# Semaphore counts re-based by one in the post-norm, feed-forward, projection and output-projection handshakes

A Trainium2 kernel in raw Bass, reviewed for correctness before it was run.

## The reference

~~~python
import math
import jax, jax.numpy as jnp
from jax import lax
import numpy as np
D_MODEL = 1024
BATCH = 1
SEQ = 512
DEPTH = 2
DEC_BATCH = 8
DEC_SEQ = 16
PAST_LEN = 512
CHUNK = 64
D_MIX = D_MODEL
H_A = 8
HEAD_DIM = 64
N_KV = 2
GROUP = H_A // N_KV
H_IDX = 8
D_IDX = 64
TOPK_MAX = 256
Q_BLOCK = 128
NUM_BUCKETS = 32
MAX_DISTANCE = 128
H_B = 4
DK_B = 64
DV_B = 64
C_CONV = 256
CONV_W = 31
D_FF = 2816
EPS = 1e-6
WIDTH_A = H_A * HEAD_DIM
WIDTH_B = H_B * DV_B
WIDTH_C = C_CONV
SPLIT_SIZES = (H_A * HEAD_DIM, N_KV * HEAD_DIM, N_KV * HEAD_DIM, H_IDX * D_IDX, D_IDX, H_IDX,
               H_B * DK_B, H_B * DK_B, H_B * DV_B, H_B * DV_B, 2 * C_CONV)
D_IN = sum(SPLIT_SIZES)
SPLIT_POINTS = tuple(int(v) for v in np.cumsum(SPLIT_SIZES)[:-1])
kernel_name = "hybrid_stream_dsa_hgrn2_conv_step"
def rms_norm(x, g):
    xf = x.astype(jnp.float32)
    y = xf * lax.rsqrt(jnp.mean(xf * xf, axis=-1, keepdims=True) + EPS)
    return (y * g.astype(jnp.float32)).astype(x.dtype)
def layer_norm(x, g, b):
    xf = x.astype(jnp.float32)
    mu = jnp.mean(xf, axis=-1, keepdims=True)
    xc = xf - mu
    y = xc * lax.rsqrt(jnp.mean(xc * xc, axis=-1, keepdims=True) + EPS)
    return (y * g.astype(jnp.float32) + b.astype(jnp.float32)).astype(x.dtype)
def half_ffn(x, norms, w_gu, w_down):
    h = rms_norm(x, norms[0])
    g, u = jnp.split(h @ w_gu, 2, axis=-1)
    return x + 0.5 * rms_norm((jax.nn.silu(g) * u) @ w_down, norms[1])
def t5_bucket(rel):
    half = NUM_BUCKETS // 2
    max_exact = half // 2
    n = jnp.abs(rel)
    big = max_exact + (jnp.log(jnp.maximum(n, 1).astype(jnp.float32) / max_exact)
                       / math.log(MAX_DISTANCE / max_exact) * (half - max_exact)).astype(jnp.int32)
    big = jnp.minimum(big, half - 1)
    return jnp.where(rel > 0, half, 0) + jnp.where(n < max_exact, n, big)
def dsa_block(q, qi, wi, k, v, ki, q_pos, topk, rel_bias):
    B, Q = q.shape[:2]
    L = k.shape[1]
    idx_logits = jnp.einsum('bqhd,bld->bqhl', qi, ki)
    score = jnp.einsum('bqh,bqhl->bql', wi, jax.nn.relu(idx_logits)).astype(jnp.float32)
    k_pos = jnp.arange(L, dtype=jnp.int32)
    admissible = (k_pos[None, :] // CHUNK) <= (q_pos[:, None] // CHUNK)
    score = jnp.where(admissible[None], score, -jnp.inf)
    _, idx = lax.top_k(score, topk)
    gather = jax.vmap(lambda a, i: a[i])
    k_sel = gather(k, idx)
    v_sel = gather(v, idx)
    valid = (idx // CHUNK) <= (q_pos[None, :, None] // CHUNK)
    bias = rel_bias[t5_bucket(idx - q_pos[None, :, None])].astype(jnp.float32)
    bias = jnp.transpose(bias.reshape(B, Q, topk, N_KV, GROUP), (0, 1, 3, 4, 2))
    s = jnp.einsum('bqhgd,bqjhd->bqhgj', q, k_sel).astype(jnp.float32) * (HEAD_DIM ** -0.5) + bias
    s = jnp.where(valid[:, :, None, None, :], s, -jnp.inf)
    p = jax.nn.softmax(s, axis=-1).astype(v.dtype)
    o = jnp.einsum('bqhgj,bqjhd->bqhgd', p, v_sel)
    return o.reshape(B, Q, WIDTH_A)
def dsa_prompt(q, qi, wi, k, v, ki, rel_bias):
    B, L = q.shape[:2]
    nb = L // Q_BLOCK
    topk = min(TOPK_MAX, L // 4)
    blk = lambda a: jnp.moveaxis(a.reshape(B, nb, Q_BLOCK, *a.shape[2:]), 1, 0)
    pos = jnp.arange(L, dtype=jnp.int32).reshape(nb, Q_BLOCK)
    o = lax.map(lambda xs: dsa_block(xs[0], xs[1], xs[2], k, v, ki, xs[3], topk, rel_bias),
                (blk(q), blk(qi), blk(wi), pos))
    return jnp.moveaxis(o, 0, 1).reshape(B, L, WIDTH_A)
def hgrn_inputs(q_b, f_b, i_b, lb):
    B, L = q_b.shape[:2]
    q = jax.nn.silu(q_b.astype(jnp.float32)).reshape(B, L, H_B, DK_B)
    z = f_b.astype(jnp.float32).reshape(B, L, H_B, DK_B)
    lb = lb.reshape(H_B, DK_B)
    log_f = jnp.logaddexp(jnp.log(lb), jnp.log1p(-lb) + jax.nn.log_sigmoid(z))
    k = (1.0 - lb) * jax.nn.sigmoid(-z)
    i = i_b.astype(jnp.float32).reshape(B, L, H_B, DV_B)
    return q, log_f, k, i
def hgrn_chunk(S, q, log_f, k, i):
    L = q.shape[1]
    A = jnp.cumsum(log_f, axis=1)
    causal = jnp.tril(jnp.ones((L, L), dtype=bool))
    diff = A[:, :, None] - A[:, None, :]
    decay = jnp.exp(jnp.where(causal[None, :, :, None, None], diff, -jnp.inf))
    scores = jnp.einsum('bihk,bijhk,bjhk->bhij', q, decay, k)
    o = (jnp.einsum('bhij,bjhv->bihv', scores, i)
         + jnp.einsum('bihk,bhkv->bihv', q * jnp.exp(A), S))
    A_last = A[:, -1]
    S_new = (jnp.exp(A_last)[..., None] * S
             + jnp.einsum('bjhk,bjhv->bhkv', jnp.exp(A_last[:, None] - A) * k, i))
    return S_new, o
def hgrn_prompt(q, log_f, k, i):
    B, L = q.shape[:2]
    nc = L // CHUNK
    to_chunks = lambda a: jnp.moveaxis(a.reshape(B, nc, CHUNK, *a.shape[2:]), 1, 0)
    S0 = jnp.zeros((B, H_B, DK_B, DV_B), jnp.float32)
    S, o = lax.scan(lambda S, xs: hgrn_chunk(S, *xs), S0,
                    (to_chunks(q), to_chunks(log_f), to_chunks(k), to_chunks(i)))
    return S, jnp.moveaxis(o, 0, 1).reshape(B, L, H_B, DV_B)
def hgrn_output(o, g_b, gnorm, dtype):
    B, L = o.shape[:2]
    on = o * lax.rsqrt(jnp.mean(o * o, axis=-1, keepdims=True) + EPS) * gnorm.astype(jnp.float32)
    out = on * jax.nn.silu(g_b.astype(jnp.float32).reshape(B, L, H_B, DV_B))
    return out.reshape(B, L, WIDTH_B).astype(dtype)
def conformer_conv(glu, buf, conv_w, conv_b, ln_g, ln_b):
    a, gate = jnp.split(glu, 2, axis=-1)
    u = a * jax.nn.sigmoid(gate)
    u_pad = jnp.concatenate([buf.astype(u.dtype), u], axis=1)
    y = lax.conv_general_dilated(u_pad, conv_w[:, None, :].astype(u.dtype), window_strides=(1,),
                                 padding='VALID', dimension_numbers=('NWC', 'WIO', 'NWC'),
                                 feature_group_count=C_CONV) + conv_b
    y = jax.nn.silu(layer_norm(y, ln_g, ln_b))
    return y, u_pad[:, -(CONV_W - 1):]
def token_mixer(h, past, w_in, w_out, rel_bias, lb, gnorm, conv_w, conv_b, ln_g, ln_b):
    B, L, _ = h.shape
    (q_a, k_a, v_a, qi, ki, wi, q_b, f_b, i_b, g_b, glu) = jnp.split(h @ w_in, SPLIT_POINTS, axis=-1)
    q_a = q_a.reshape(B, L, N_KV, GROUP, HEAD_DIM)
    k_a = k_a.reshape(B, L, N_KV, HEAD_DIM)
    v_a = v_a.reshape(B, L, N_KV, HEAD_DIM)
    qi = qi.reshape(B, L, H_IDX, D_IDX)
    wi = wi * (H_IDX ** -0.5)
    qb, log_f, kb, ib = hgrn_inputs(q_b, f_b, i_b, lb)
    if past is None:
        o_a = dsa_prompt(q_a, qi, wi, k_a, v_a, ki, rel_bias)
        S_new, o_b = hgrn_prompt(qb, log_f, kb, ib)
        buf = jnp.zeros((B, CONV_W - 1, C_CONV), h.dtype)
    else:
        k_c, v_c, ki_c, S0, buf = past
        k_all = jnp.concatenate([k_c.astype(k_a.dtype), k_a], axis=1)
        v_all = jnp.concatenate([v_c.astype(v_a.dtype), v_a], axis=1)
        ki_all = jnp.concatenate([ki_c.astype(ki.dtype), ki], axis=1)
        q_pos = k_c.shape[1] + jnp.arange(L, dtype=jnp.int32)
        topk = min(TOPK_MAX, k_all.shape[1] // 4)
        o_a = dsa_block(q_a, qi, wi, k_all, v_all, ki_all, q_pos, topk, rel_bias)
        S_new, o_b = hgrn_chunk(S0.astype(jnp.float32), qb, log_f, kb, ib)
    o_b = hgrn_output(o_b, g_b, gnorm, h.dtype)
    o_c, buf_new = conformer_conv(glu, buf, conv_w, conv_b, ln_g, ln_b)
    mix = jnp.concatenate([o_a.astype(h.dtype), o_b, o_c.astype(h.dtype)], axis=-1) @ w_out
    return mix, (k_a, v_a, ki, S_new.astype(h.dtype), buf_new)
def trunk_layer(x, past, norm_ffn1, ffn1_w_gate_up, ffn1_w_down, norm_mix, w_in, w_out, rel_bias, lb, gnorm,
                conv_w, conv_b, conv_ln_g, conv_ln_b, norm_ffn2, ffn2_w_gate_up, ffn2_w_down):
    x = half_ffn(x, norm_ffn1, ffn1_w_gate_up, ffn1_w_down)
    m, st = token_mixer(rms_norm(x, norm_mix[0]), past, w_in, w_out, rel_bias, lb, gnorm,
                        conv_w, conv_b, conv_ln_g, conv_ln_b)
    x = x + rms_norm(m, norm_mix[1])
    x = half_ffn(x, norm_ffn2, ffn2_w_gate_up, ffn2_w_down)
    return x, st
def setup_inputs(seed: int = 0) -> dict:
    key = jax.random.key(seed)
    ks = jax.random.split(key, 32)
    f32 = jnp.float32
    nrm = lambda k, shape, scale: jax.random.normal(k, shape, f32) * scale
    gain = lambda k, shape: 1.0 + 0.05 * jax.random.normal(k, shape, f32)
    return {
        "x_prompt": nrm(ks[0], (BATCH, SEQ, D_MODEL), 1.0),
        "x_sample": nrm(ks[1], (DEC_BATCH, DEC_SEQ, D_MODEL), 1.0),
        "cache_attn_k": nrm(ks[2], (DEPTH, DEC_BATCH, PAST_LEN, N_KV, HEAD_DIM), 1.0),
        "cache_attn_v": nrm(ks[3], (DEPTH, DEC_BATCH, PAST_LEN, N_KV, HEAD_DIM), 1.0),
        "cache_idx_k": nrm(ks[4], (DEPTH, DEC_BATCH, PAST_LEN, D_IDX), 1.0),
        "state_hgrn": nrm(ks[5], (DEPTH, DEC_BATCH, H_B, DK_B, DV_B), 0.5),
        "state_conv": nrm(ks[6], (DEPTH, DEC_BATCH, CONV_W - 1, C_CONV), 0.5),
        "norm_ffn1": gain(ks[7], (DEPTH, 2, D_MODEL)),
        "ffn1_w_gate_up": nrm(ks[8], (DEPTH, D_MODEL, 2 * D_FF), D_MODEL ** -0.5),
        "ffn1_w_down": nrm(ks[9], (DEPTH, D_FF, D_MODEL), D_FF ** -0.5),
        "norm_mix": gain(ks[10], (DEPTH, 2, D_MODEL)),
        "w_in": nrm(ks[11], (DEPTH, D_MODEL, D_IN), D_MODEL ** -0.5),
        "w_out": nrm(ks[12], (DEPTH, D_MIX, D_MODEL), D_MIX ** -0.5),
        "rel_bias": nrm(ks[13], (NUM_BUCKETS, H_A), 0.5),
        "hgrn_lb_logits": nrm(ks[14], (DEPTH, H_B * DK_B), 1.0),
        "hgrn_gnorm": gain(ks[15], (DEPTH, DV_B)),
        "conv_w": nrm(ks[16], (DEPTH, CONV_W, C_CONV), CONV_W ** -0.5),
        "conv_b": nrm(ks[17], (DEPTH, C_CONV), 0.02),
        "conv_ln_g": gain(ks[18], (DEPTH, C_CONV)),
        "conv_ln_b": nrm(ks[19], (DEPTH, C_CONV), 0.02),
        "norm_ffn2": gain(ks[20], (DEPTH, 2, D_MODEL)),
        "ffn2_w_gate_up": nrm(ks[21], (DEPTH, D_MODEL, 2 * D_FF), D_MODEL ** -0.5),
        "ffn2_w_down": nrm(ks[22], (DEPTH, D_FF, D_MODEL), D_FF ** -0.5),
    }
def reference(x_prompt, x_sample, cache_attn_k, cache_attn_v, cache_idx_k, state_hgrn, state_conv,
              norm_ffn1, ffn1_w_gate_up, ffn1_w_down, norm_mix, w_in, w_out, rel_bias,
              hgrn_lb_logits, hgrn_gnorm, conv_w, conv_b, conv_ln_g, conv_ln_b,
              norm_ffn2, ffn2_w_gate_up, ffn2_w_down):
    p_lb = jax.nn.softmax(hgrn_lb_logits.astype(jnp.float32), axis=0)
    lb_all = jnp.cumsum(p_lb, axis=0)
    lb_all = lb_all - lb_all[0]
    xp, xs = x_prompt, x_sample
    st_prompt = ([], [], [], [], [])
    st_sample = ([], [], [], [], [])
    for l in range(DEPTH):
        params = (norm_ffn1[l], ffn1_w_gate_up[l], ffn1_w_down[l], norm_mix[l], w_in[l], w_out[l], rel_bias,
                  lb_all[l], hgrn_gnorm[l], conv_w[l], conv_b[l], conv_ln_g[l], conv_ln_b[l],
                  norm_ffn2[l], ffn2_w_gate_up[l], ffn2_w_down[l])
        xp, sp = trunk_layer(xp, None, *params)
        past = (cache_attn_k[l], cache_attn_v[l], cache_idx_k[l], state_hgrn[l], state_conv[l])
        xs, ss = trunk_layer(xs, past, *params)
        for j in range(5):
            st_prompt[j].append(sp[j])
            st_sample[j].append(ss[j])
    k_p, v_p, ki_p, s_p, c_p = [jnp.stack(a, axis=0) for a in st_prompt]
    k_s, v_s, ki_s, s_s, c_s = [jnp.stack(a, axis=0) for a in st_sample]
    return (xp, xs, k_p, v_p, ki_p, s_p, c_p, k_s, v_s, ki_s, s_s, c_s)
_drawn_inputs = setup_inputs
def setup_inputs(seed=0):
    import zlib
    import numpy as np
    out = dict(_drawn_inputs(seed))
    spreads = {}
    factors = {'conv_ln_b': 2.763}
    for name, (base, spread) in spreads.items():
        noise = np.random.default_rng([zlib.crc32(name.encode()), seed]).standard_normal(out[name].shape)
        drawn = base * np.exp(spread * noise) if base else spread * noise
        out[name] = __import__('jax').numpy.asarray(drawn.astype(out[name].dtype))
    for name, factor in factors.items():
        out[name] = (out[name] * factor).astype(out[name].dtype)
    return out
~~~

## The kernel before

This version passed the check below.

Parts that the change does not touch are left out, as marked.

~~~python
from contextlib import ExitStack
import concourse.bass as bass
from concourse import mybir
F32 = mybir.dt.float32
I32 = mybir.dt.int32
ALU = mybir.AluOpType
ACT = mybir.ActivationFunctionType
DEPTH, D, DFF = 2, 1024, 2816
SEQ, NS, LS, PAST = 512, 8, 16, 512
TOK = SEQ + NS * LS
HALF = TOK // 2
KD = D // 128
KF = DFF // 128
CHUNK = 64
EPS = 1e-6
NEW = SEQ // 128
TAPS = 31
QI, KI, KA, VA, IB, QA, QB, FB, GB, CA, CG = 0, 4, 5, 6, 7, 9, 13, 15, 17, 19, 21
NPROJ = 23
TOPK_P, TOPK_S = SEQ // 4, (PAST + LS) // 4
LALL = PAST + LS
TAKEN = -3.0e38
BARRED = -1.0e30
MASKED = float(2.0 ** 100)
WI_SCALE = 8 ** -0.5
REL0 = PAST + LS - 1
NREL = 656
P_GAIN = {"ffn1": (0, 8), "mix": (16, 24), "ffn2": (32, 40)}
P_TAP, P_CB, P_LNG, P_LNB, P_GN = 48, 48 + 2 * TAPS, 50 + 2 * TAPS, 52 + 2 * TAPS, 54 + 2 * TAPS
NPAR = P_GN + 1
C_ID, C_BLK, C_WSEL, C_ROW, C_HEAD, C_BM = 0, 128, 256, 1280, 2304, 2432
NCONST = 2440
def build(nc, ins, outs):
    stack = ExitStack()
    with stack:
        def sb(name, shape, dt=F32):
            return stack.enter_context(nc.sbuf_tensor(name, shape, dt))
        all_sems = []
        def sem(name):
            s = stack.enter_context(nc.semaphore(name))
            all_sems.append(s)
            return s
        x = sb("x", [128, KD, TOK])
        h = sb("h", [128, KD, TOK])
# ... lines 45 to 54 left out
        ps = stack.enter_context(nc.psum_tensor("ps", [128, 8, 512], F32))
        mix = h
        act_t, proj = big, big
        ident = cst[:, C_ID:C_ID + 128]
# ... lines 59 to 63 left out
        class Carve:
            def __init__(self, at=0):
                self.at = at
            def __call__(self, *shape):
# ... lines 68 to 73 left out
                if len(shape) == 1:
                    return v
                names = "abcd"[:len(shape)]
                return v.rearrange(f"p ({' '.join(names)}) -> p {' '.join(names)}",
                                   **dict(zip(names, shape)))
        carve = Carve()
        y = carve(KD, TOK)
        dw = carve(2, KF, 128)
        sqb = carve(2, TOK)
        ssum = carve(TOK)
        rs = carve(TOK)
        sg = carve(2, TOK)
        def halves(view):
            return view.rearrange("p (a n) -> p a n", a=2)
        gw_in = [sem(f"gw_in{j}") for j in range(2)]
        dw_in = [sem(f"dw_in{j}") for j in range(2)]
        stored = sem("stored")
        par_in = sem("par_in")
        const_in, table_ready, table_out, toep_in, ones_ready = (
            sem("const_in"), sem("table_ready"), sem("table_out"), sem("toep_in"), sem("ones_ready"))
        lb_step, table_mm, x_in, lb_exp = sem("lb_step"), sem("table_mm"), sem("x_in"), sem("lb_exp")
        t_rel = arena[0:32, 0:8]
        t_hot = arena[0:32, 8:8 + NREL]
# ... lines 97 to 111 left out
                sp.dma_start(toep[:], bass.AP(tensor=table.tensor, offset=REL0 - (SEQ - 128),
                                              ap=[[NREL - 1, 128], [128 * NREL, 8], [1, 512]])).then_inc(toep_in, 16)
                for hd in range(8):
                    sp.dma_start(toeps[16 * hd:16 * hd + 16, :],
                                 bass.AP(tensor=table.tensor, offset=hd * 128 * NREL + REL0 - PAST,
                                         ap=[[NREL - 1, 16], [1, LALL]])).then_inc(toep_in, 16)
                sp.wait_ge(toep_in, 16 * 9)
                sp.wait_ge(x_in, 16)
            @block.tensor
            def _(pe):
                pe.wait_ge(const_in, 80)
                for c in range(2):
                    pe.matmul(ps[0:8, c, 0:NREL // 2], t_rel, t_hot[:, c * (NREL // 2):(c + 1) * (NREL // 2)],
                              start=True, stop=True).then_inc(table_mm, 1)
            @block.scalar
            def _(act):
                for c in range(2):
                    act.wait_ge(table_mm, c + 1)
                    act.activation(t_neg[:, c * (NREL // 2):(c + 1) * (NREL // 2)], ps[0:8, c, 0:NREL // 2],
                                   ACT.Copy, scale=8.0).then_inc(table_ready, 1)
                act.wait_ge(lb_step, 3)
                act.activation(t_lbe[:, 0:4], t_lbe[:, 4:8], ACT.Exp).then_inc(lb_exp, 1)
            @block.gpsimd
            def _(pool):
                pool.memset(ones[:], 1.0).then_inc(ones_ready, 1)
            @block.vector
            def _(dve):
                dve.wait_ge(const_in, 80)
                l0, l1 = t_lbe[:, 0:2], t_lbe[:, 2:4]
                dve.tensor_tensor(t_lbm[:, 0:2], l0, l1, ALU.max).then_inc(lb_step, 1)
                dve.wait_ge(lb_step, 1)
                dve.tensor_tensor(t_lbe[:, 4:6], l0, t_lbm[:, 0:2], ALU.subtract).then_inc(lb_step, 1)
                dve.tensor_tensor(t_lbe[:, 6:8], l1, t_lbm[:, 0:2], ALU.subtract).then_inc(lb_step, 1)
                dve.wait_ge(lb_exp, 1)
                dve.tensor_tensor(t_lbm[:, 0:2], l0, l1, ALU.add).then_inc(lb_step, 1)
                dve.wait_ge(lb_step, 4)
                dve.reciprocal(t_lbm[:, 2:4], t_lbm[:, 0:2]).then_inc(lb_step, 1)
                dve.wait_ge(lb_step, 5)
                dve.tensor_tensor(t_lbe[:, 4:6], l0, t_lbm[:, 2:4], ALU.mult).then_inc(lb_step, 1)
                dve.tensor_tensor(t_lbe[:, 6:8], l1, t_lbm[:, 2:4], ALU.mult).then_inc(lb_step, 1)
                dve.wait_ge(lb_step, 7)
                dve.tensor_tensor(t_lb[:, 2:4], t_lbe[:, 4:6], t_lbe[:, 6:8], ALU.add).then_inc(lb_step, 1)
                dve.tensor_tensor(lb_all[:, 0, 0:2], t_lbe[:, 4:6], t_lbe[:, 4:6], ALU.subtract).then_inc(lb_step, 1)
                dve.wait_ge(lb_step, 8)
                dve.tensor_tensor(lb_all[:, 1, 0:2], t_lb[:, 2:4], t_lbe[:, 4:6], ALU.subtract).then_inc(lb_step, 1)
                dve.wait_ge(lb_step, 10)
                dve.tensor_scalar(lb_all[:, :, 2:4], lb_all[:, :, 0:2], -1.0, 1.0, ALU.mult, ALU.add).then_inc(lb_step, 1)
        def clear(sems):
            with nc.Block() as block:
                @block.sync
                def _(sp):
                    for s in sems:
                        sp.sem_clear(s)
        def ones_sum(pe, bank, view, done):
            for a in range(2):
                mm = pe.matmul(ps[:, bank + a, 0:HALF], ones[:], view[:, a * HALF:(a + 1) * HALF],
                               start=True, stop=True)
            mm.then_inc(done, 1)
        def prenorm(tag):
            squared, summed, total, root, rsqrt, h_ready = (
                sem(f"{tag}_{n}") for n in ("squared", "summed", "total", "root", "rsqrt", "h_ready"))
            def act_part(act):
                for k in range(KD):
                    if k >= 2:
                        act.wait_ge(summed, k)
                    act.activation(sqb[:, k % 2], x[:, k], ACT.Square).then_inc(squared, 1)
                act.wait_ge(total, 1)
                act.activation(halves(rs), ps[:, 0:2, 0:HALF], ACT.Sqrt, bias=EPS, scale=1.0 / D).then_inc(root, 1)
            def pe_part(pe):
                pe.wait_ge(summed, KD + 1)
                ones_sum(pe, 0, ssum, total)
            def dve_part(dve, gain):
                dve.memset(ssum, 0.0).then_inc(summed, 1)
                for k in range(KD):
                    dve.wait_ge(squared, k + 1)
                    dve.wait_ge(summed, k + 1)
                    dve.tensor_tensor(ssum, ssum, sqb[:, k % 2], ALU.add).then_inc(summed, 1)
                dve.wait_ge(root, 1)
                dve.reciprocal(rs, rs).then_inc(rsqrt, 1)
                dve.wait_ge(rsqrt, 1)
                for k in range(KD):
                    dve.scalar_tensor_tensor(out=h[:, k], in0=x[:, k], scalar=par[:, gain + k:gain + k + 1],
                                             in1=rs, op0=ALU.mult, op1=ALU.mult).then_inc(h_ready, 1)
            return act_part, pe_part, dve_part, h_ready
        def postnorm(tag, factor):
            y_done, evac, squared, summed, total, root, rsqrt, scaled, added = (
                sem(f"{tag}_{n}") for n in ("y_done", "y_copied", "y_squared", "y_summed", "y_total",
                                            "y_root", "y_rsqrt", "y_scaled", "x_added"))
            yv = y.rearrange("p (i j) n -> p i j n", j=2)
            def act_tile(act, i, j):
                act.wait_ge(y_done, i * 2 + (j + 1))
                act.wait_ge(summed, i * 2 + j)
                act.activation(halves(sqb[:, j]), ps[:, 4 * j:4 * j + 2, 0:HALF], ACT.Square).then_inc(squared, 1)
            def dve_tile(dve, i, j):
                dve.wait_ge(y_done, i * 2 + (j + 1))
                dve.wait_ge(squared, i * 2 + (j + 1))
                dve.tensor_copy(halves(yv[:, i, j, :]), ps[:, 4 * j:4 * j + 2, 0:HALF]).then_inc(evac, 1)
                dve.wait_ge(summed, i * 2 + (j + 1))
                dve.tensor_tensor(ssum, ssum, sqb[:, j], ALU.add).then_inc(summed, 1)
            def act_end(act):
                act.wait_ge(total, 1)
                act.activation(halves(rs), ps[:, 2:4, 0:HALF], ACT.Sqrt, bias=EPS / factor ** 2,
                               scale=1.0 / (D * factor ** 2)).then_inc(root, 1)
            def dve_end(dve, gain):
                dve.wait_ge(root, 1)
                dve.reciprocal(rs, rs).then_inc(rsqrt, 1)
                dve.wait_ge(rsqrt, 1)
                dve.wait_ge(evac, KD)
                for k in range(KD):
                    dve.scalar_tensor_tensor(out=y[:, k], in0=y[:, k], scalar=par[:, gain + k:gain + k + 1],
                                             in1=rs, op0=ALU.mult, op1=ALU.mult).then_inc(scaled, 1)
                for k in range(KD):
                    dve.wait_ge(scaled, k + 1)
                    dve.tensor_tensor(x[:, k], x[:, k], y[:, k], ALU.add).then_inc(added, 1)
            def pe_end(pe):
                pe.wait_ge(summed, KD + 1)
                ones_sum(pe, 2, ssum, total)
            return act_tile, act_end, dve_tile, dve_end, pe_end, y_done, evac, summed
        def ffn(l, tag, wgu, wd, gw0, dw0, after):
            act_pre, pe_pre, dve_pre, h_ready = prenorm(tag)
            act_tile, act_end, dve_tile, dve_end, pe_end, y_done, y_copied, y_summed = postnorm(tag, 0.5)
            gu_done, silu_ready, act_ready, ss_ready = (
                sem(f"{tag}_{n}") for n in ("gu_done", "silu_ready", "act_ready", "ss_ready"))
            act_v = act_t[:, 0:KF].rearrange("p (i j) n -> p i j n", j=2)
            wgu_v = wgu.rearrange("l (i j) p n -> l i j p n", j=2)
            wd_v = wd.rearrange("l (i j) p n -> l i j p n", j=2)
            with nc.Block() as block:
                @block.sync
                def _(sp):
                    for j in range(2):
                        sp.dma_start(dw[:, j], wd_v[l, 0, j]).then_inc(dw_in[j], 16)
                    with sp.Fori(0, KF // 2 - 1) as i:
                        for j in range(2):
                            sp.wait_ge(gu_done, i * 2 + (j + 1))
                            sp.dma_start(gw[:, j], wgu_v[l, i + 1, j]).then_inc(gw_in[j], 16)
                    after(sp, gu_done, KF)
                    with sp.Fori(0, KD // 2 - 1) as i:
                        for j in range(2):
                            sp.wait_ge(y_done, i * 2 + (j + 1))
                            sp.dma_start(dw[:, j], wd_v[l, i + 1, j]).then_inc(dw_in[j], 16)
                @block.tensor
                def _(pe):
                    pe_pre(pe)
                    pe.wait_ge(h_ready, KD)
                    with pe.Fori(0, KF // 2) as i:
                        for j in range(2):
                            pe.wait_ge(gw_in[j], i * 16 + (8 * gw0 + 16))
                            pe.wait_ge(act_ready, i * 2 + j)
                            for k in range(KD):
                                for u in range(2):
                                    for a in range(2):
                                        mm = pe.matmul(ps[:, 4 * j + 2 * u + a, 0:HALF],
                                                       gw[:, j, k, 128 * u:128 * u + 128],
                                                       h[:, k, a * HALF:(a + 1) * HALF],
                                                       start=(k == 0), stop=(k == KD - 1))
                            mm.then_inc(gu_done, 1)
                    pe.wait_ge(act_ready, KF + 1)
                    pe.wait_ge(ss_ready, 1)
                    with pe.Fori(0, KD // 2) as i:
                        for j in range(2):
                            pe.wait_ge(dw_in[j], i * 16 + (8 * dw0 + 16))
                            pe.wait_ge(y_summed, i * 2 + j)
                            for k in range(KF):
                                for a in range(2):
                                    mm = pe.matmul(ps[:, 4 * j + a, 0:HALF], dw[:, j, k],
                                                   act_t[:, k, a * HALF:(a + 1) * HALF],
                                                   start=(k == 0), stop=(k == KF - 1))
                            mm.then_inc(y_done, 1)
                    pe_end(pe)
                @block.scalar
                def _(act):
                    act_pre(act)
                    with act.Fori(0, KF // 2) as i:
                        for j in range(2):
                            act.wait_ge(gu_done, i * 2 + (j + 1))
                            act.wait_ge(act_ready, i * 2 + j)
                            act.activation(halves(sg[:, j]), ps[:, 4 * j:4 * j + 2, 0:HALF],
                                           ACT.Silu).then_inc(silu_ready, 1)
                    with act.Fori(0, KD // 2) as i:
                        for j in range(2):
                            act_tile(act, i, j)
                    act_end(act)
                @block.vector
                def _(dve):
                    dve_pre(dve, P_GAIN[tag][0])
                    dve.sem_inc(act_ready, 1)
                    with dve.Fori(0, KF // 2) as i:
                        for j in range(2):
                            dve.wait_ge(silu_ready, i * 2 + (j + 1))
                            dve.tensor_tensor(halves(act_v[:, i, j, :]), halves(sg[:, j]),
                                              ps[:, 4 * j + 2:4 * j + 4, 0:HALF], ALU.mult).then_inc(act_ready, 1)
                    dve.memset(ssum, 0.0).then_inc(y_summed, 1)
                    dve.sem_inc(ss_ready, 1)
                    with dve.Fori(0, KD // 2) as i:
                        for j in range(2):
                            dve_tile(dve, i, j)
                    dve_end(dve, P_GAIN[tag][1])
        def projections(l, gw0):
            act_pre, pe_pre, dve_pre, h_ready = prenorm("proj")
            done, copied_a, copied_d = sem("proj_done"), sem("proj_copied_act"), sem("proj_copied_dve")
            w = ins["w_in"].rearrange("l (i j) p n -> l i j p n", j=2)
            pv = proj[:].rearrange("p (i j c) n -> p i j c n", j=2, c=2)
            with nc.Block() as block:
                @block.sync
                def _(sp):
                    with sp.Fori(0, 5) as i:
                        for j in range(2):
                            sp.wait_ge(done, i * 2 + (j + 1))
                            sp.dma_start(gw[:, j], w[l, i + 1, j]).then_inc(gw_in[j], 16)
                    for j in range(2):
                        sp.wait_ge(done, 11 + j)
                        sp.dma_start(gw[:, j], ins["w_out"][l, j]).then_inc(gw_in[j], 16)
                def tiles(pe, j, n):
                    for k in range(KD):
                        for c in range(n):
                            for a in range(2):
                                mm = pe.matmul(ps[:, 4 * j + 2 * c + a, 0:HALF],
                                               gw[:, j, k, 128 * c:128 * c + 128],
                                               h[:, k, a * HALF:(a + 1) * HALF],
                                               start=(k == 0), stop=(k == KD - 1))
                    mm.then_inc(done, 1)
                @block.tensor
                def _(pe):
                    pe_pre(pe)
                    pe.wait_ge(h_ready, KD)
                    with pe.Fori(0, 5) as i:
                        for j in range(2):
                            pe.wait_ge(gw_in[j], i * 16 + (8 * gw0 + 16))
                            pe.wait_ge(copied_a, i * 2 + j)
                            pe.wait_ge(copied_d, i * 2 + j)
                            tiles(pe, j, 2)
                    for j in range(2):
                        pe.wait_ge(gw_in[j], 80 + 8 * gw0 + 16)
                        pe.wait_ge(copied_a, 10 + j)
                        pe.wait_ge(copied_d, 10 + j)
                        tiles(pe, j, 2 - j)
                @block.scalar
                def _(act):
                    act_pre(act)
                    act.sem_inc(copied_a, 1)
                    with act.Fori(0, 6) as i:
                        for j in range(2):
                            act.wait_ge(done, i * 2 + (j + 1))
                            act.activation(halves(pv[:, i, j, 0, :]), ps[:, 4 * j:4 * j + 2, 0:HALF],
                                           ACT.Copy).then_inc(copied_a, 1)
                @block.vector
                def _(dve):
                    dve_pre(dve, P_GAIN["mix"][0])
                    dve.sem_inc(copied_d, 1)
                    with dve.Fori(0, 5) as i:
                        for j in range(2):
                            dve.wait_ge(done, i * 2 + (j + 1))
                            dve.tensor_copy(halves(pv[:, i, j, 1, :]), ps[:, 4 * j + 2:4 * j + 4, 0:HALF]).then_inc(copied_d, 1)
                    dve.wait_ge(done, 11)
                    dve.tensor_copy(halves(pv[:, 5, 0, 1, :]), ps[:, 2:4, 0:HALF]).then_inc(copied_d, 1)
        def output_projection(l, gw0, after):
            act_tile, act_end, dve_tile, dve_end, pe_end, y_done, y_copied, y_summed = postnorm("mix", 1.0)
            w = ins["w_out"]
            with nc.Block() as block:
                @block.sync
                def _(sp):
                    for j in range(2):
                        sp.wait_ge(y_done, 2 * j + 2)
                        sp.dma_start(gw[:, j], w[l, j + 2]).then_inc(gw_in[j], 16)
                    after(sp, y_done, KD)
                @block.tensor
                def _(pe):
                    for d in range(KD):
                        s = d // 2
                        if d % 2 == 0:
                            pe.wait_ge(gw_in[s % 2], 8 * gw0 + 16 * (s // 2) + 16)
                        pe.wait_ge(y_summed, d)
                        for k in range(KD):
                            for a in range(2):
                                mm = pe.matmul(ps[:, 4 * (d % 2) + a, 0:HALF],
                                               gw[:, s % 2, k, 128 * (d % 2):128 * (d % 2) + 128],
                                               mix[:, k, a * HALF:(a + 1) * HALF],
                                               start=(k == 0), stop=(k == KD - 1))
                        mm.then_inc(y_done, 1)
                    pe_end(pe)
                @block.scalar
                def _(act):
                    with act.Fori(0, KD // 2) as i:
                        for j in range(2):
                            act_tile(act, i, j)
                    act_end(act)
                @block.vector
                def _(dve):
                    dve.memset(ssum, 0.0).then_inc(y_summed, 1)
                    with dve.Fori(0, KD // 2) as i:
                        for j in range(2):
                            dve_tile(dve, i, j)
                    dve_end(dve, P_GAIN["mix"][1])
        def flat(view):
            return view.rearrange("p a n -> p (a n)")
        def keys_of(t):
            return 128 * (t + 1), 64 * t * (t + 1)
        keep = Carve()
        tok = keep(5, 384)
        vnew = keep(NS, 128)
        msk = keep(1280)
        msk_s = keep(LALL)
        kid = keep(TOK)
        wi_t = keep(5, 8)
        kept = keep.at
        NIDX = 24
        lbc = sb("lbc", [128, 4])
        def select_and_convolve(l):
            carve = Carve(kept)
            rb = carve(3, LALL)
            wall = carve(NS, 128)
            icb = carve(2, PAST)
            up = carve(2, SEQ + TAPS - 1)
            us = carve(2, NS, LS + TAPS - 1)
            dg = carve(8, 128)
            yc = carve(2, TOK)
            top8 = carve(4, 8)
            sqc = proj[:, CG:CG + 2]
            qis = proj[:, NPROJ, 0:512].rearrange("p (b n) -> p b n", b=NS)
            mean, crs = proj[:, CA], proj[:, CA + 1]
            (tok_mm, vnew_mm, wall_mm, tok_ready, vnew_ready, wall_ready, kid_ready, logits, relu_done, weighed,
             mixed, barred, scored, topped, replaced, masks, ic_in, gate_sig, glu_ready, conv_in, padded,
             diag_ready, tap_done, conv_done, yc_ready, mean_mm, mean_ready, centred, csq_ready, cvar_mm, croot,
             crsqrt, cnorm, conv_out) = (
                sem(f"sel_{n}") for n in (
                    "tok_mm", "vnew_mm", "wall_mm", "tok_ready", "vnew_ready", "wall_ready", "kid_ready", "logits",
                    "relu_done", "weighed", "mixed", "barred", "scored", "topped", "replaced", "masks", "ic_in",
                    "gate_sig", "glu_ready", "conv_in", "padded", "diag_ready", "tap_done", "conv_done", "yc_ready",
                    "mean_mm", "mean_ready", "centred", "csq_ready", "cvar_mm", "croot", "crsqrt", "cnorm",
                    "conv_out"))
            ic_in1, qis_ready = sem("sel_ic_in1"), sem("sel_qis_ready")
            ic_sems = [ic_in, ic_in1]
            units = [(t, hd) for t in range(1, NEW) for hd in range(8)]
            rows = [(msk[:, keys_of(t)[1]:keys_of(t)[1] + keys_of(t)[0]], TOPK_P) for t in range(1, NEW)]
            rows.append((msk_s, TOPK_S))
            rounds = max(-(-k // 8) for _, k in rows)
            with nc.Block() as block:
                @block.sync
                def _(sp):
                    for g in range(2):
                        sp.dma_start(us[:, g, :, 0:TAPS - 1], ins["cb"][l, :, g]).then_inc(conv_in, 16)
                    for b in range(NS):
                        if b >= 2:
                            sp.wait_ge(logits, NIDX + b - 1)
                        sp.dma_start(icb[:, b % 2], ins["ic"][l, b]).then_inc(ic_sems[b % 2], 16)
                    for n, c in enumerate((KA, VA, KI)):
                        sp.dma_start(outs["kvi"][l, n], proj[:, c]).then_inc(conv_out, 16)
                    sp.wait_ge(padded, 1)
                    sp.wait_ge(glu_ready, 4)
                    sp.wait_ge(conv_in, 32)
                    sp.dma_start(outs["conv_p"][l], up[:, :, SEQ:]).then_inc(conv_out, 16)
                    sp.dma_start(outs["conv_s"][l], us[:, :, :, LS:]).then_inc(conv_out, 16)
                    sp.wait_ge(conv_out, 80)
                @block.gpsimd
                def _(pool):
                    pool.memset(up[:, :, 0:TAPS - 1], 0.0).then_inc(padded, 1)
                    for g in range(2):
                        pool.wait_ge(gate_sig, g + 1)
                        pool.tensor_tensor(up[:, g, TAPS - 1:], proj[:, CA + g, 0:SEQ], proj[:, CG + g, 0:SEQ],
                                           ALU.mult).then_inc(glu_ready, 1)
                        pool.tensor_tensor(us[:, g, :, TAPS - 1:],
                                           proj[:, CA + g, SEQ:].rearrange("p (b i) -> p b i", b=NS),
                                           proj[:, CG + g, SEQ:].rearrange("p (b i) -> p b i", b=NS),
                                           ALU.mult).then_inc(glu_ready, 1)
                    for g in range(2):
                        for w in range(TAPS):
                            n = g * TAPS + w
                            if n >= 8:
                                pool.wait_ge(tap_done, n - 7)
                            c = P_TAP + g * TAPS + w
                            pool.tensor_scalar(dg[:, n % 8], ident, par[:, c:c + 1], None, ALU.mult).then_inc(diag_ready, 1)
                    for g in range(2):
                        pool.wait_ge(mean_ready, 1)
                        pool.tensor_tensor(yc[:, g], yc[:, g], mean, ALU.subtract).then_inc(centred, 1)
                    for g in range(2):
                        pool.wait_ge(crsqrt, 1)
                        pool.wait_ge(centred, g + 1)
                        pool.wait_ge(csq_ready, g + 1)
                        pool.tensor_tensor(yc[:, g], yc[:, g], crs, ALU.mult).then_inc(cnorm, 1)
                @block.tensor
# ... lines 492 to 562 left out
                def _(act):
# ... lines 564 to 596 left out
                    for g in range(2):
                        act.wait_ge(cnorm, g + 1)
                        act.activation(mix[:, 6 + g], yc[:, g], ACT.Silu, bias=par[:, P_LNB + g:P_LNB + g + 1],
                                       scale=par[:, P_LNG + g:P_LNG + g + 1]).then_inc(conv_done, 1)
                @block.vector
# ... lines 602 to 654 left out
        def attend(l):
# ... lines 656 to 665 left out
            (bias_ready, s_done, low_ready, exp_done, recip_ready, p_ready, turned, pt_ready, pv_done, o_copied, kc_in0,
             kc_in1) = (sem(f"att_{n}") for n in (
                 "bias_ready", "s_done", "low_ready", "exp_done", "recip_ready", "p_ready", "turned", "pt_ready",
                 "pv_done", "o_copied", "cache_in0", "cache_in1"))
            qas_ready = sem("att_qas_ready")
            kc_sems = [kc_in0, kc_in1, sem("att_cache_in2")]
            NPU = 32
            units = [("p", t, hd) for t in range(NEW) for hd in range(8)] + [("s", b, 0) for b in range(NS)]
            NU = len(units)
            with nc.Block() as block:
# ... lines 676 to 690 left out
                def scores(pe, u):
# ... lines 692 to 695 left out
                    if kind == "p":
                        r, g = 64 * (hd // 4), hd % 4
                        keys, _ = keys_of(t)
                        pe.matmul(ps[:, q, 0:keys], proj[r:r + 64, QA + g, 128 * t:128 * t + 128],
                                  proj[r:r + 64, KA, 0:keys], start=True, stop=True).then_inc(s_done, 1)
                        return
                    b = t
                    new = slice(SEQ + LS * b, SEQ + LS * b + LS)
# ... lines 704 to 727 left out
                def values(pe, u):
                    kind, t, hd = units[u]
                    pe.wait_ge(pt_ready, u + 1)
                    if kind == "p":
# ... lines 732 to 737 left out
                        mm.then_inc(pv_done, 1)
                        return
                    b = t
                    if b == 0:
# ... lines 742 to 784 left out
                def _(dve):
# ... lines 786 to 808 left out
                    for u in range(NU + 1):
# ... lines 810 to 813 left out
                        if u >= 3 and (u - 3) % 8 == 7 and (u - 3) < NPU:
                            t = (u - 3) // 8
                            dve.wait_ge(pv_done, 8 * t + 8)
                            dve.tensor_copy(mix[:, 0:4, 128 * t:128 * t + 128],
                                            ps[:, 7, :].rearrange("p (g i) -> p g i", g=4)).then_inc(o_copied, 1)
                    dve.wait_ge(pv_done, NU)
                    dve.tensor_copy(mix[:, 0:4, SEQ:].rearrange("p g (b i) -> p g b i", b=NS),
                                    ps[:, 7, :].rearrange("p (b g i) -> p g b i", b=NS, g=4)).then_inc(o_copied, 1)
        def recur(l):
# ... lines 823 to 839 left out
            (s0_in, q_act, sig_f, sig_k, gate_act, lb_ready, f_ready, k_ready, level_mm, scored, folded_q, folded_k,
             folded_t, im_ready, kst_mm, kst_ready, u_mm, u_ready, state, new_scaled, new_ready, o_mm, o_copied,
             o_squared, osum_mm, oroot, orsqrt, o_normed, mixed, saved) = (sem(f"rec_{n}") for n in (
                 "s0_in", "q_act", "sig_f", "sig_k", "gate_act", "lb_ready", "f_ready", "k_ready", "level_mm",
                 "scored", "folded_q", "folded_k", "folded_t", "im_ready", "kst_mm", "kst_ready", "u_mm", "u_ready",
# ... lines 845 to 850 left out
            NP = len(prods)
            def fold_count(i):
                return 1 + min(i, 4) + 2 * max(i - 4, 0)
            with nc.Block() as block:
                @block.sync
# ... lines 856 to 970 left out
                def _(dve):
# ... lines 972 to 1033 left out
                    dve.wait_ge(u_ready, 4)
                    dve.sem_inc(state, 1)
                    for c in range(8):
                        dve.wait_ge(state, 2 * c + 2)
# ... lines 1038 to 1061 left out
                    dve.wait_ge(gate_act, 1)
                    dve.tensor_tensor(flat(mix[:, 4:6]), flat(o), flat(gate), ALU.mult).then_inc(mixed, 1)
        def mixer(l):
            select_and_convolve(l)
            attend(l)
            recur(l)
        def load_pairs(w, l, n0):
            def after(sp, done, n):
                for j in range(2):
                    sp.wait_ge(done, n - 1 + j)
                    sp.dma_start(gw[:, j], w[l, n0 + j]).then_inc(gw_in[j], 16)
            return after
        clear(all_sems)
        with nc.Fori(0, DEPTH) as l:
# ... lines 1076 to 1093 left out
def _constants(np):
# ... lines 1095 to 1112 left out
    for t in range(NREL):
        rel = t - REL0
        b = sum(abs(rel) >= s for s in starts) - 1
        hot[b + (16 if rel > 0 else 0), t] = 1.0
    return c.astype(np.float32), lv, hot.astype(np.float32)
def kernel(**inputs):
    import numpy as np
# ... lines 1120 to 1125 left out
    def chan(a, n):
        return np.moveaxis(a.reshape(a.shape[:-1] + (n, 128)), -1, -2)
    def pairs(w):
        l, _, n = w.shape
        return np.ascontiguousarray(w.reshape(l, KD, 128, n // 256, 256).transpose(0, 3, 2, 1, 4)).reshape(
            l, n // 256, 128, KD * 256)
    def gate_up(w):
        g, u = w[:, :, :DFF].reshape(DEPTH, D, KF, 128), w[:, :, DFF:].reshape(DEPTH, D, KF, 128)
        return pairs(np.stack([g, u], 3).reshape(DEPTH, D, 2 * DFF))
    def down(w):
        return np.ascontiguousarray(w.reshape(DEPTH, KF, 128, KD, 128).transpose(0, 3, 2, 1, 4)).reshape(
            DEPTH, KD, 128, KF * 128)
    heads = np.concatenate([np.r_[64 * g:64 * g + 64, 64 * (4 + g):64 * (4 + g) + 64] for g in range(4)])
    w_in = v["w_in"]
# ... lines 1140 to 1174 left out
    for name, a in arrays.items():
        args[f"in_{name}"] = np.ascontiguousarray(a)
        dt = _mybir.dt.from_np(args[f"in_{name}"].dtype)
        ins[name] = nc.dram_tensor(f"in_{name}", args[f"in_{name}"].shape, dt, kind="ExternalInput").ap()
    ins["table"] = nc.dram_tensor("bias_table", (8, 128, NREL), _mybir.dt.float32, kind="Internal").ap()
    for name, shape in shapes.items():
        outs[name] = nc.dram_tensor(f"out_{name}", shape, _mybir.dt.float32, kind="ExternalOutput").ap()
# ... lines 1182 to 1186 left out
    def states(s):
        s = s.reshape(DEPTH, 2, 64, -1, 2, 2, 64)
        s = np.stack([s[:, r_, :, :, :, r_] for r_ in range(2)], 1)
        return s.transpose(0, 3, 4, 1, 2, 5).reshape(DEPTH, -1, 4, 64, 64)
    cp = r["out_conv_p"].transpose(0, 3, 2, 1).reshape(DEPTH, 1, TAPS - 1, 256)
    cs = r["out_conv_s"].transpose(0, 3, 4, 2, 1).reshape(DEPTH, NS, TAPS - 1, 256)
    c = np.ascontiguousarray
    return (c(xo[:SEQ]).reshape(1, SEQ, D), c(xo[SEQ:]).reshape(NS, LS, D),
            c(kp[:, 0]).reshape(DEPTH, 1, SEQ, 2, 64), c(kp[:, 1]).reshape(DEPTH, 1, SEQ, 2, 64),
            c(kp[:, 2, :, :64]).reshape(DEPTH, 1, SEQ, 64), states(r["out_hgrn_p"]), c(cp),
# ... lines 1197 to 1199 left out
~~~

## The change

The change raises the starting credit of the handshake semaphores so that every trip, the first included, waits for a value of at least one. `act_ready`, `copied_a` and `copied_d` now start with two credits. `summed` gets its two from a new `dve_start` helper, which pairs the clearing of `ssum` with one extra increment. All dependent waits move up by one, and the separate `ss_ready` semaphore and the unused `y_copied` return value go away.

~~~diff
--- before.py
+++ after.py
@@ -199,16 +199,19 @@
                                             "y_root", "y_rsqrt", "y_scaled", "x_added"))
             yv = y.rearrange("p (i j) n -> p i j n", j=2)
             def act_tile(act, i, j):
                 act.wait_ge(y_done, i * 2 + (j + 1))
-                act.wait_ge(summed, i * 2 + j)
+                act.wait_ge(summed, i * 2 + (j + 1))
                 act.activation(halves(sqb[:, j]), ps[:, 4 * j:4 * j + 2, 0:HALF], ACT.Square).then_inc(squared, 1)
             def dve_tile(dve, i, j):
                 dve.wait_ge(y_done, i * 2 + (j + 1))
                 dve.wait_ge(squared, i * 2 + (j + 1))
                 dve.tensor_copy(halves(yv[:, i, j, :]), ps[:, 4 * j:4 * j + 2, 0:HALF]).then_inc(evac, 1)
-                dve.wait_ge(summed, i * 2 + (j + 1))
+                dve.wait_ge(summed, i * 2 + (j + 2))
                 dve.tensor_tensor(ssum, ssum, sqb[:, j], ALU.add).then_inc(summed, 1)
+            def dve_start(dve):
+                dve.memset(ssum, 0.0).then_inc(summed, 1)
+                dve.sem_inc(summed, 1)
             def act_end(act):
                 act.wait_ge(total, 1)
                 act.activation(halves(rs), ps[:, 2:4, 0:HALF], ACT.Sqrt, bias=EPS / factor ** 2,
                                scale=1.0 / (D * factor ** 2)).then_inc(root, 1)
@@ -223,16 +226,16 @@
                 for k in range(KD):
                     dve.wait_ge(scaled, k + 1)
                     dve.tensor_tensor(x[:, k], x[:, k], y[:, k], ALU.add).then_inc(added, 1)
             def pe_end(pe):
-                pe.wait_ge(summed, KD + 1)
+                pe.wait_ge(summed, KD + 2)
                 ones_sum(pe, 2, ssum, total)
-            return act_tile, act_end, dve_tile, dve_end, pe_end, y_done, evac, summed
+            return act_tile, act_end, dve_start, dve_tile, dve_end, pe_end, y_done, summed
         def ffn(l, tag, wgu, wd, gw0, dw0, after):
             act_pre, pe_pre, dve_pre, h_ready = prenorm(tag)
-            act_tile, act_end, dve_tile, dve_end, pe_end, y_done, y_copied, y_summed = postnorm(tag, 0.5)
-            gu_done, silu_ready, act_ready, ss_ready = (
-                sem(f"{tag}_{n}") for n in ("gu_done", "silu_ready", "act_ready", "ss_ready"))
+            act_tile, act_end, dve_start, dve_tile, dve_end, pe_end, y_done, y_summed = postnorm(tag, 0.5)
+            gu_done, silu_ready, act_ready = (
+                sem(f"{tag}_{n}") for n in ("gu_done", "silu_ready", "act_ready"))
             act_v = act_t[:, 0:KF].rearrange("p (i j) n -> p i j n", j=2)
             wgu_v = wgu.rearrange("l (i j) p n -> l i j p n", j=2)
             wd_v = wd.rearrange("l (i j) p n -> l i j p n", j=2)
             with nc.Block() as block:
@@ -255,23 +258,22 @@
                     pe.wait_ge(h_ready, KD)
                     with pe.Fori(0, KF // 2) as i:
                         for j in range(2):
                             pe.wait_ge(gw_in[j], i * 16 + (8 * gw0 + 16))
-                            pe.wait_ge(act_ready, i * 2 + j)
+                            pe.wait_ge(act_ready, i * 2 + (j + 1))
                             for k in range(KD):
                                 for u in range(2):
                                     for a in range(2):
                                         mm = pe.matmul(ps[:, 4 * j + 2 * u + a, 0:HALF],
                                                        gw[:, j, k, 128 * u:128 * u + 128],
                                                        h[:, k, a * HALF:(a + 1) * HALF],
                                                        start=(k == 0), stop=(k == KD - 1))
                             mm.then_inc(gu_done, 1)
-                    pe.wait_ge(act_ready, KF + 1)
-                    pe.wait_ge(ss_ready, 1)
+                    pe.wait_ge(act_ready, KF + 2)
                     with pe.Fori(0, KD // 2) as i:
                         for j in range(2):
                             pe.wait_ge(dw_in[j], i * 16 + (8 * dw0 + 16))
-                            pe.wait_ge(y_summed, i * 2 + j)
+                            pe.wait_ge(y_summed, i * 2 + (j + 1))
                             for k in range(KF):
                                 for a in range(2):
                                     mm = pe.matmul(ps[:, 4 * j + a, 0:HALF], dw[:, j, k],
                                                    act_t[:, k, a * HALF:(a + 1) * HALF],
@@ -283,9 +285,9 @@
                     act_pre(act)
                     with act.Fori(0, KF // 2) as i:
                         for j in range(2):
                             act.wait_ge(gu_done, i * 2 + (j + 1))
-                            act.wait_ge(act_ready, i * 2 + j)
+                            act.wait_ge(act_ready, i * 2 + (j + 1))
                             act.activation(halves(sg[:, j]), ps[:, 4 * j:4 * j + 2, 0:HALF],
                                            ACT.Silu).then_inc(silu_ready, 1)
                     with act.Fori(0, KD // 2) as i:
                         for j in range(2):
@@ -293,16 +295,15 @@
                     act_end(act)
                 @block.vector
                 def _(dve):
                     dve_pre(dve, P_GAIN[tag][0])
-                    dve.sem_inc(act_ready, 1)
+                    dve.sem_inc(act_ready, 2)
                     with dve.Fori(0, KF // 2) as i:
                         for j in range(2):
                             dve.wait_ge(silu_ready, i * 2 + (j + 1))
                             dve.tensor_tensor(halves(act_v[:, i, j, :]), halves(sg[:, j]),
                                               ps[:, 4 * j + 2:4 * j + 4, 0:HALF], ALU.mult).then_inc(act_ready, 1)
-                    dve.memset(ssum, 0.0).then_inc(y_summed, 1)
-                    dve.sem_inc(ss_ready, 1)
+                    dve_start(dve)
                     with dve.Fori(0, KD // 2) as i:
                         for j in range(2):
                             dve_tile(dve, i, j)
                     dve_end(dve, P_GAIN[tag][1])
@@ -336,37 +337,37 @@
                     pe.wait_ge(h_ready, KD)
                     with pe.Fori(0, 5) as i:
                         for j in range(2):
                             pe.wait_ge(gw_in[j], i * 16 + (8 * gw0 + 16))
-                            pe.wait_ge(copied_a, i * 2 + j)
-                            pe.wait_ge(copied_d, i * 2 + j)
+                            pe.wait_ge(copied_a, i * 2 + (j + 1))
+                            pe.wait_ge(copied_d, i * 2 + (j + 1))
                             tiles(pe, j, 2)
                     for j in range(2):
                         pe.wait_ge(gw_in[j], 80 + 8 * gw0 + 16)
-                        pe.wait_ge(copied_a, 10 + j)
-                        pe.wait_ge(copied_d, 10 + j)
+                        pe.wait_ge(copied_a, 11 + j)
+                        pe.wait_ge(copied_d, 11 + j)
                         tiles(pe, j, 2 - j)
                 @block.scalar
                 def _(act):
                     act_pre(act)
-                    act.sem_inc(copied_a, 1)
+                    act.sem_inc(copied_a, 2)
                     with act.Fori(0, 6) as i:
                         for j in range(2):
                             act.wait_ge(done, i * 2 + (j + 1))
                             act.activation(halves(pv[:, i, j, 0, :]), ps[:, 4 * j:4 * j + 2, 0:HALF],
                                            ACT.Copy).then_inc(copied_a, 1)
                 @block.vector
                 def _(dve):
                     dve_pre(dve, P_GAIN["mix"][0])
-                    dve.sem_inc(copied_d, 1)
+                    dve.sem_inc(copied_d, 2)
                     with dve.Fori(0, 5) as i:
                         for j in range(2):
                             dve.wait_ge(done, i * 2 + (j + 1))
                             dve.tensor_copy(halves(pv[:, i, j, 1, :]), ps[:, 4 * j + 2:4 * j + 4, 0:HALF]).then_inc(copied_d, 1)
                     dve.wait_ge(done, 11)
                     dve.tensor_copy(halves(pv[:, 5, 0, 1, :]), ps[:, 2:4, 0:HALF]).then_inc(copied_d, 1)
         def output_projection(l, gw0, after):
-            act_tile, act_end, dve_tile, dve_end, pe_end, y_done, y_copied, y_summed = postnorm("mix", 1.0)
+            act_tile, act_end, dve_start, dve_tile, dve_end, pe_end, y_done, y_summed = postnorm("mix", 1.0)
             w = ins["w_out"]
             with nc.Block() as block:
                 @block.sync
                 def _(sp):
@@ -379,9 +380,9 @@
                     for d in range(KD):
                         s = d // 2
                         if d % 2 == 0:
                             pe.wait_ge(gw_in[s % 2], 8 * gw0 + 16 * (s // 2) + 16)
-                        pe.wait_ge(y_summed, d)
+                        pe.wait_ge(y_summed, d + 1)
                         for k in range(KD):
                             for a in range(2):
                                 mm = pe.matmul(ps[:, 4 * (d % 2) + a, 0:HALF],
                                                gw[:, s % 2, k, 128 * (d % 2):128 * (d % 2) + 128],
@@ -396,9 +397,9 @@
                             act_tile(act, i, j)
                     act_end(act)
                 @block.vector
                 def _(dve):
-                    dve.memset(ssum, 0.0).then_inc(y_summed, 1)
+                    dve_start(dve)
                     with dve.Fori(0, KD // 2) as i:
                         for j in range(2):
                             dve_tile(dve, i, j)
                     dve_end(dve, P_GAIN["mix"][1])
~~~

## The check

The check is the build for the chip, then a run in the instruction-level simulator with its race detector on. The run must end, and the outputs must be finite and agree with the reference within bounds. The ways it can end:

A. it passes
B. a data race: two accesses to the same memory (SBUF, PSUM or DRAM) that nothing orders, a PSUM bank conflict among them
C. a semaphore race: a wait that different increments can meet, or an increment or clear that is not ordered with a wait and can change what the wait sees
D. deadlock or hang: instructions wait on each other for ever, whether the build finds the cycle, the simulator stops, or the run times out
E. NaN or inf turns up in an output or on the way
F. wrong values: finite, but they differ from the reference by more than the check allows
G. a read of memory that was never written or still holds another tile's data, or an access out of bounds
H. the build refuses the kernel: no space, an operand or instruction that the hardware rules do not allow, or a check of the builder such as low-precision accumulation
I. the chip stops the program with an error

## The review, before the run

**`act_ready` (ffn).** `dve.sem_inc(act_ready, 2)` runs before any product, so product m completing leaves m+3. PE tile n refills the banks that product n-2 read, and it waits for n+1 = (n-2)+3, which is exact. ACT reuses `sg[:, j]` under the same count. The final `pe.wait_ge(act_ready, KF + 2)` is two credits plus 22 products. The credit precedes product 0 in DVE order, and product 0 also waits for `silu_ready`, so each value has one possible source. Safe.

**`copied_a` / `copied_d`.** Both start at two, and copy m leaves m+3. Tile n waits for n+1, and the two tail tiles wait for 11 and 12. Tile 11 needs copy 9, which leaves 12. Final totals are 14 and 13, so no wait asks for too much. The credits come after `act_pre` and `dve_pre`, which do not depend on the projection tiles, so there is no cycle. Safe.

**`summed` totals.** The memset and the `sem_inc` give 2, and add m leaves m+3.
- `dve_tile` n waits for n+2: both starting increments for n=0, add n-1 afterwards.
- `act_tile` n waits for n+1: add n-2, which frees `sqb[:, j]`.
- PE tile n waits for n+1, which frees the PSUM pair. The copy precedes the add on DVE.
- `pe_end` waits for KD+2 = 10, which is add 7.

No deadlock, and no add can read `ssum` before its memset has landed.

**`summed` start, the place that deserves the least trust.** `dve_start` issues
`dve.memset(ssum, 0.0).then_inc(summed, 1)` and then `dve.sem_inc(summed, 1)`, with no wait between them. The first increment fires when the memset completes over 640 columns. The second is handled by the sequencer, which waits only for the memset to be dispatched. The Trainium skill's PSUM page makes this distinction for an increment on a trailing nop. Nothing orders the two increments, so either may be the one that takes `summed` from 0 to 1.

Value 1 is now waited on. With i=0, j=0, `act_tile` executes `act.wait_ge(summed, 1)`. PE's first down tile executes `pe.wait_ge(y_summed, 1)`, and output projection's d=0 does the same. Two different increments can meet these waits. Before the change the memset was the only source of value 1, and the extra signal lived on its own semaphore, `ss_ready`.

Waits for 2 need both increments, and every later increment follows the DVE wait for 2, so only value 1 is ambiguous.

The ambiguity does not corrupt data. The first ACT square writes `sqb`, not `ssum`. PE's first down tile is covered by `act_ready` in ffn, and in output projection no earlier tile of that block used the bank. A detector that checks which increment satisfies a wait would still object. One that looks only at memory, or that treats DVE's stream as fully ordered, would pass it.

**Removal of `ss_ready`.** PE still waits for all products before the down tiles, so no memory ordering is lost.

**Unpacking.** `postnorm` returns eight values and both callers take eight. No visible code uses `y_copied`.

**Layout, numerics, space.** Shapes, banks, dtypes and arithmetic are unchanged, and one semaphore fewer is allocated per ffn. The increment of 2 is new in the visible code, but `sem_inc` already takes a count.

Chances: A 0.31, B 0.03, C 0.58, D 0.03, E 0.01, F 0.01, G 0.01, H 0.02, I 0.00.

Forecast: C

## The result

The version failed with a semaphore race.

~~~text
SemaphoreRace: PE (I-395) waits for semaphore $124 ffn1_y_summed >= 1, which can be met by DVE (I-618) (incremented it to 1) and also by DVE (I-619) (incremented it to 2): on hardware the wait may pass after either.
~~~

## The repair

A later version passed the same check. Against the failing version:

~~~diff
--- before.py
+++ after.py
@@ -188,35 +188,36 @@
                     dve.tensor_tensor(ssum, ssum, sqb[:, k % 2], ALU.add).then_inc(summed, 1)
                 dve.wait_ge(root, 1)
                 dve.reciprocal(rs, rs).then_inc(rsqrt, 1)
                 dve.wait_ge(rsqrt, 1)
                 for k in range(KD):
                     dve.scalar_tensor_tensor(out=h[:, k], in0=x[:, k], scalar=par[:, gain + k:gain + k + 1],
                                              in1=rs, op0=ALU.mult, op1=ALU.mult).then_inc(h_ready, 1)
             return act_part, pe_part, dve_part, h_ready
         def postnorm(tag, factor):
-            y_done, evac, squared, summed, total, root, rsqrt, scaled, added = (
-                sem(f"{tag}_{n}") for n in ("y_done", "y_copied", "y_squared", "y_summed", "y_total",
+            y_done, evac, squared, cleared, summed, total, root, rsqrt, scaled, added = (
+                sem(f"{tag}_{n}") for n in ("y_done", "y_copied", "y_squared", "y_cleared", "y_summed", "y_total",
                                             "y_root", "y_rsqrt", "y_scaled", "x_added"))
             yv = y.rearrange("p (i j) n -> p i j n", j=2)
             def act_tile(act, i, j):
                 act.wait_ge(y_done, i * 2 + (j + 1))
                 act.wait_ge(summed, i * 2 + (j + 1))
                 act.activation(halves(sqb[:, j]), ps[:, 4 * j:4 * j + 2, 0:HALF], ACT.Square).then_inc(squared, 1)
             def dve_tile(dve, i, j):
                 dve.wait_ge(y_done, i * 2 + (j + 1))
                 dve.wait_ge(squared, i * 2 + (j + 1))
                 dve.tensor_copy(halves(yv[:, i, j, :]), ps[:, 4 * j:4 * j + 2, 0:HALF]).then_inc(evac, 1)
                 dve.wait_ge(summed, i * 2 + (j + 2))
                 dve.tensor_tensor(ssum, ssum, sqb[:, j], ALU.add).then_inc(summed, 1)
             def dve_start(dve):
-                dve.memset(ssum, 0.0).then_inc(summed, 1)
-                dve.sem_inc(summed, 1)
+                dve.memset(ssum, 0.0).then_inc(cleared, 1)
+                dve.wait_ge(cleared, 1)
+                dve.sem_inc(summed, 2)
             def act_end(act):
                 act.wait_ge(total, 1)
                 act.activation(halves(rs), ps[:, 2:4, 0:HALF], ACT.Sqrt, bias=EPS / factor ** 2,
                                scale=1.0 / (D * factor ** 2)).then_inc(root, 1)
             def dve_end(dve, gain):
                 dve.wait_ge(root, 1)
                 dve.reciprocal(rs, rs).then_inc(rsqrt, 1)
                 dve.wait_ge(rsqrt, 1)
                 dve.wait_ge(evac, KD)
~~~

## Which parts matter

Each of these was run through the same check:

- only the part of the repair at lines 197 to 198 (from `y_done, evac, squared, summed, total, root, rsqrt, scaled, added = (`) of the failing version: failed with a semaphore race, as before

## Why

**The fault.** The new helper raises one semaphore twice, from two kinds of instruction:

`dve.memset(ssum, 0.0).then_inc(summed, 1)`
`dve.sem_inc(summed, 1)`

No wait stands between them. The memset's increment fires when the engine has finished writing `ssum`. The second is a plain semaphore operation. The Trainium skill's page "PSUM — Partial Sum Buffer" says that such operations run on the sequencer, which waits only for earlier instructions to be dispatched. So either increment may take `summed` from 0 to 1.

**How the message comes about.** The change moved the waits up by one. In `ffn`, PE executes `pe.wait_ge(y_summed, i * 2 + (j + 1))`, which asks for 1 only at i=0, j=0. `pe_end` asks for 10. The waiter named, `ffn1_y_summed >= 1`, is therefore the wait before the first down tile. The two DVE instructions named have adjacent numbers and take the value to 1 and then to 2. In DVE code order those are the memset and the `sem_inc`, since the first add waits for 2.

**Why the earlier version passed.** ACT's and PE's first-trip waits on `summed` asked for 0. Their second-trip waits and the first add on DVE asked for 1, which the memset alone supplied; the extra signal in `ffn` had its own semaphore, `ss_ready`. Putting a second, unordered increment on `summed` gave value 1 a second possible source, and that created the race.

**A contrast inside the same change.** `dve.sem_inc(act_ready, 2)`, `act.sem_inc(copied_a, 2)` and `dve.sem_inc(copied_d, 2)` give two credits in a single increment. Waits for 1 and for 2 are then both met by that one instruction. Only `dve_start` splits its two credits.

**The repair.** The memset now raises `cleared`, DVE waits for `cleared`, and `dve.sem_inc(summed, 2)` follows. `summed` jumps from 0 to 2 in one step, so a wait for 1 has one source.

`dve.wait_ge(cleared, 1)` does separate work. It makes the credit imply that `ssum` is zero, and it orders the memset before the first add. Leaving that wait out was not run. By the code it would remove the semaphore race but leave no semaphore wait ordering the memset before the add.

The repair is a cure, since passing the wait now has one definite meaning. `postnorm` is shared, so it also covers the like waits for 1 in `act_tile` and at d=0 of `output_projection`.

The declaration of `cleared` was run alone and failed as before. It only supplies the name that the `dve_start` lines use, and those lines carry the cure.

**Not settled.** The message names one waiter, so no run shows whether the ACT wait or the output-projection wait would have been reported in turn. Keeping `summed` and placing `dve.wait_ge(summed, 1)` between the two original lines would also order the increments; not run.

## On a chip

By the visible code, the early pass would do no harm on a chip. The wait for 1 protects no data, the first down tile is held by `pe.wait_ge(act_ready, KF + 2)`, and the first add waits for 2, which needs the memset's own increment. That the two increments can land in either order rests on the skill page's account of sequencer instructions; no chip run is shown.

## The review in hindsight

The review was right, and for the reason the tool gave. The deciding step was to ask of each waited value which instruction can produce it: "Value 1 is now waited on", next to two increments with "no wait between them". It named the same first-trip PE wait that the message reports.

It also kept two questions apart. It showed that totals and memory ordering hold, and still saw that the handshake was ambiguous. Its remaining doubt, the 0.31 for a pass, was whether the checker looks only at memory or treats DVE's stream as fully ordered. The run answers that it does neither here. No real flaw shows in its counts; the word "now" should not be read as saying that value 1 was not waited on before, since second trips and the first add already asked for it.

## What to carry to other kernels

When a change re-bases semaphore counts, list for every waited value the instructions that could bring the semaphore to it, and look hardest at values that have gained a source. An engine instruction's completion increment followed by a bare `sem_inc` on the same semaphore is not ordered by standing in that order in the code. Give several starting credits in one increment, and if the credit must also mean that an engine write has landed, wait for that write on its own semaphore first. Correct totals do not show that a wait has a single source.
